# A change to a kernel

A Trainium2 kernel in Tile. Each change is traced through the code before it is run; then its result is given, and at the end why.

## The inputs

From the reference program:

~~~python
D_MODEL = 1024
BATCH = 1
SEQ = 512
DEPTH = 2
DEC_BATCH = 1
DEC_SEQ = 256
PAST_LEN = 128
HEAD_DIM = 64
N_ATT_HEADS = 8
D_ATT = N_ATT_HEADS * HEAD_DIM
D_CONV = D_MODEL - D_ATT
D_IN = 3 * D_ATT + 2 * D_CONV
CONV_KERNEL = 31
FFN_CONV_KERNEL = 3
D_FF = 2816
DILATED_PATTERNS = ((128, 1), (512, 4), (2048, 16))
N_BUCKETS = 32
REL_MAX_DIST = 1024
EPS = 1e-6
NEG = -1e30
ATT_SCALE = 1.0 / math.sqrt(HEAD_DIM)
kernel_name = "hybrid_dilated_conformer_encoder"
_drawn_inputs = setup_inputs
def setup_inputs(seed: int = 0) -> dict:
    key = jax.random.key(seed)
    ks = jax.random.split(key, 20)
    f32 = jnp.float32
    nrm = lambda k, shape, s: jax.random.normal(k, shape, f32) * s
    return {
        "x_prompt": nrm(ks[0], (BATCH, SEQ, D_MODEL), 1.0),
        "x_sample": nrm(ks[1], (DEC_BATCH, DEC_SEQ, D_MODEL), 1.0),
        "c_prompt": nrm(ks[2], (BATCH, D_MODEL), 1.0),
        "c_sample": nrm(ks[3], (DEC_BATCH, D_MODEL), 1.0),
        "rel_bias": nrm(ks[4], (N_BUCKETS, N_ATT_HEADS), 0.5),
        "norm1_g": 1.0 + nrm(ks[5], (DEPTH, D_MODEL), 0.05),
        "norm2_g": 1.0 + nrm(ks[6], (DEPTH, D_MODEL), 0.05),
        "w_ada": nrm(ks[7], (DEPTH, D_MODEL, 6 * D_MODEL), 0.5 * D_MODEL ** -0.5),
        "b_ada": nrm(ks[8], (DEPTH, 6 * D_MODEL), 0.02),
        "w_in": nrm(ks[9], (DEPTH, D_MODEL, D_IN), D_MODEL ** -0.5),
        "q_norm_g": 1.0 + nrm(ks[10], (DEPTH, HEAD_DIM), 0.05),
        "k_norm_g": 1.0 + nrm(ks[11], (DEPTH, HEAD_DIM), 0.05),
        "conv_dw_w": nrm(ks[12], (DEPTH, CONV_KERNEL, D_CONV), CONV_KERNEL ** -0.5),
        "conv_dw_b": nrm(ks[13], (DEPTH, D_CONV), 0.02),
        "conv_ln_g": 1.0 + nrm(ks[14], (DEPTH, D_CONV), 0.05),
        "conv_ln_b": nrm(ks[15], (DEPTH, D_CONV), 0.02),
        "w_out": nrm(ks[16], (DEPTH, D_MODEL, D_MODEL), D_MODEL ** -0.5),
        "w_up": nrm(ks[17], (DEPTH, D_MODEL, 2 * D_FF), D_MODEL ** -0.5),
        "ffn_dw_w": nrm(ks[18], (DEPTH, FFN_CONV_KERNEL, D_FF), FFN_CONV_KERNEL ** -0.5),
        "w_down": nrm(ks[19], (DEPTH, D_FF, D_MODEL), D_FF ** -0.5),
    }
def setup_inputs(seed=0):
    import zlib
    import numpy as np
    out = dict(_drawn_inputs(seed))
    spreads = {}
    factors = {'rel_bias': 3.025,
     'norm1_g': 4.844,
     'q_norm_g': 8.0,
     'k_norm_g': 8.0,
     'conv_dw_b': 8.0,
     'conv_ln_g': 4.951,
     'conv_ln_b': 8.0}
    for name, (base, spread) in spreads.items():
        noise = np.random.default_rng([zlib.crc32(name.encode()), seed]).standard_normal(out[name].shape)
        drawn = base * np.exp(spread * noise) if base else spread * noise
        out[name] = __import__('jax').numpy.asarray(drawn.astype(out[name].dtype))
    for name, factor in factors.items():
        out[name] = (out[name] * factor).astype(out[name].dtype)
    return out
~~~

## The kernel

This version passes the check below. Parts that the changes do not touch are left out, as marked.

~~~python
import heapq
import math
from contextlib import ExitStack
import numpy as np
import concourse.bass as bass
import concourse.tile as tile
from concourse import mybir
from concourse._compat import with_exitstack
from concourse.masks import make_identity
F32 = mybir.dt.float32
F32R = mybir.dt.float32r
AF = mybir.ActivationFunctionType
ALU = mybir.AluOpType
PSUM = bass.MemoryType.PSUM
P = 128
D = 1024
NT = 768
S0, S1 = 512, 256
GROUPS = ((0, S0), (S0, S1))
L = 2
KD = D // P
HD = 64
NH = 8
DFF = 2816
NF = DFF // P
TAPS = 31
PAD = TAPS // 2
OFF1 = S0 + PAD
UPW = NT + 3 * PAD
ACW = NT + PAD
EPS = 1e-6
BIG = 1e30
CHUNKS = (4, 4, 4, 4, 2, 4)
RAW = 5
ACT = 28
AR = 2
PAIRS = 4
ADA_MIX = (2, 20)
ADA_FFN = (2, 56)
RATES = (0.7, 0.7, 0.5, 0.8)
GAPS = (0.9, 0.9, 0.6)
AT_DELAY = (0.5, 2.5, 2.2, 2.0)
LN_DELAY = (1.6, 2.0, 1.6, 1.0)
QK_DELAY = (3.0, 2.5)
TILE_GAP = (0.8, 0.5)
SUM_DELAY = (1.0, 8.0)
SQ_DELAY = (0.0, 1.0)
LIVE = 5
NORM_ACT = True
@with_exitstack
def encoder(ctx: ExitStack, tc: tile.TileContext, xT, cT, rel_bias, onehot, nlog, wada, wadaT, wada_g2, bada,
            norm_g, wada0, w_in, qk_g, conv_w, conv_v, w_out, w_up, ffn_w, w_down, yT):
    nc = tc.nc
    ctx.enter_context(tc.manual_schedule())
    pool = lambda name, bufs, **k: ctx.enter_context(tc.tile_pool(name=name, bufs=bufs, **k))
    const = pool("const", 1)
    act = pool("act", ACT)
    wraw = pool("wraw", RAW)
    whl = pool("whl", PAIRS)
    att = pool("att", 4)
    small = pool("small", 6)
    psum = pool("psum", 8, space=PSUM)
    dram = pool("dram", 1, space=bass.MemoryType.DRAM)
    def at(name):
        return act.tile([P, NT], F32R, tag="act", name=name)
    def af(name):
        return act.tile([P, NT], F32, tag="act", name=name)
    def wide(name, w):
        return act.tile([P, w], F32, tag="wide", name=name, bufs=5)
    def bank(name):
        return psum.tile([P, 512], F32, tag="ps", name=name)
    busy = [0]
    def tmp(name, held=True):
        busy[0] += held
        return att.tile([P, 512], F32, tag="sp", name=name, bufs=6)
    def st(name, n):
        return small.tile([P, n], F32, tag=f"s{n}", name=name)
    clock = [0.0]
    seq = [0]
    due = []
    done = set()
    demand = {}
    side = {"gen": None, "gap": 1.0, "acc": 0.0}
    conv_bg = {"gen": None, "rate": 0.0, "acc": 0.0}
    def after(dt, fn):
        seq[0] += 1
        heapq.heappush(due, (clock[0] + dt, seq[0], fn))
    def run_due():
        while due and due[0][0] <= clock[0]:
            heapq.heappop(due)[2]()
    def conv_step(force=False):
        if conv_bg["gen"] is not None and (force or conv_bg["acc"] >= 0.86):
            conv_bg["acc"] -= 0.86
            if next(conv_bg["gen"], 0) == 0:
                conv_bg["gen"] = None
    def side_step():
        if side["gen"] is not None and next(side["gen"], 0) == 0:
            side["gen"] = None
    def tick(dt, main=True):
        clock[0] += dt
        run_due()
        if main:
            feed()
        if conv_bg["gen"] is not None:
            conv_bg["acc"] = min(conv_bg["acc"] + dt * conv_bg["rate"], 2.0)
            conv_step()
        if main and side["gen"] is not None:
            side["acc"] = min(side["acc"] + dt, 1.5 * side["gap"])
            if side["acc"] >= side["gap"]:
                side["acc"] -= side["gap"]
                side_step()
    def wait(*keys):
        for key in keys:
            while key not in done:
                if key in demand:
                    demand.pop(key)()
                elif due:
                    t, _, fn = heapq.heappop(due)
                    clock[0] = max(clock[0], t)
                    fn()
                elif side["gen"] is not None:
                    side_step()
                elif conv_bg["gen"] is not None:
                    conv_step(True)
                else:
                    raise RuntimeError(f"nothing left to emit for {key}")
    ident = const.tile([P, P], F32, name="ident")
    make_identity(nc, ident)
    ones = const.tile([P, 1], F32, name="ones")
    nc.vector.memset(ones, 1.0)
    mhalf = const.tile([P, 16], F32, name="mhalf")
    nc.vector.memset(mhalf, -0.5)
    sel = const.tile([P, 2], F32, name="sel")
# ... lines 134 to 137 left out
    def load_const(name, src):
        t = const.tile(list(src.shape), F32, name=name)
        nc.sync.dma_start(t, src)
        return t
    c_sb = load_const("c_sb", cT)
    sc = const.tile([P, KD, 32], F32, name="sc")
    nc.vector.memset(sc, 0.0)
    nc.scalar.activation(sc[:, :, 0:2], c_sb, AF.Silu)
    bada_sb = load_const("bada_sb", bada)
    ng_sb = load_const("ng_sb", norm_g)
    qkg_sb = load_const("qkg_sb", qk_g)
    x = [const.tile([P, NT], F32, name=f"x{j}") for j in range(KD)]
    for j in range(KD):
        nc.sync.dma_start(x[j], xT[:, j, :])
    stream = []
    def ada_items(l, kind, js):
        return [("a", l, kind, j, q) for j in js for q in range(2)]
    def layer_items(l):
        mix = [w_in[l, u] for u in range(20)]
        mix += [w_out[l, u] for u in range(8)]
        ff, u0, f = [], 0, 0
        pend = 0
        for n, nk in enumerate(CHUNKS):
            hold = nk if n == len(CHUNKS) - 1 else 1
            for i in range(nk):
                ff += [w_up[l, 2 * f], w_up[l, 2 * f + 1]]
                f += 1
                if i == hold - 1:
                    ff += [w_down[l, u0 + q] for q in range(pend)]
                    u0 += pend
            pend = nk
        ff += [w_down[l, u0 + q] for q in range(pend)]
        return [("w", a) for a in mix], [("w", a) for a in ff]
    def spread(items, extra, first, last):
        out, n = [], 0
        for i, it in enumerate(items):
            out.append(it)
            while n < len(extra) and i >= first + n * (last - first) / len(extra):
                out.append(extra[n])
                n += 1
        return out
    for l in range(L):
        mix, ff = layer_items(l)
        if l == 0:
            mix = spread(mix, ada_items(0, 2, range(KD // 2)) + ada_items(0, 1, range(KD)), *ADA_MIX)
        if l + 1 < L:
            late = [("d", l + 1, 8 * c + j) for c in (1, 0, 2, 4, 3, 5) for j in range(KD)]
            if l == 0:
                late = [("d", 0, 40 + j) for j in range(KD)] + late
            ff = spread(ff, late, *ADA_FFN)
        stream += mix + ff
    raws = [it[1] if it[0] == "w" else wada[it[3] + KD * (it[2] == 2), it[4]] if it[0] == "a" else wada_g2[it[2] - 40] if it[1] == 0 else wadaT[it[1] - 1, it[2]] for it in stream]
    loaded = []
    state = {"item": 0, "live": 0, "n": 0, "fed": 0.0, "hold": True}
    ready = []
    def load_ahead(n):
        while len(loaded) < min(len(raws), n):
            r = wraw.tile([P, 8 * P], F32, tag="raw", name=f"raw{len(loaded)}")
            nc.sync.dma_start(r, raws[len(loaded)])
            loaded.append(r)
    mod = [const.tile([P, 48, 2], F32, name=f"mod{l}") for l in range(L)]
    A = [const.tile([P, 2, KD, 2], F32, name=f"A{l}") for l in range(L)]
    opened = {}
    def ada_rows(ps, w, k0):
        for k in range(w.shape[1]):
            c = 32 * ((k0 + k) % 4)
            nc.tensor.matmul(ps[c:c + 32, :256], sc[:, k0 + k, :], w[:, k, :],
                             start=(k0 + k < 4), stop=(k0 + k >= 4), tile_position=(0, c))
        clock[0] += 0.13 * w.shape[1]
    def ada_columns(l, kind, j, ps):
        r = small.tile([P, 256], F32, tag="ar", name=f"ar{l}{kind}{j}", bufs=AR)
        nc.scalar.activation(r, ps[:, :256], AF.Copy)
        def second():
            p2 = bank(f"adb{l}{kind}{j}")
            cols = (8 + j, j) if kind == 0 else (32 + j, 24 + j) if kind == 1 else (16 + 2 * j, 17 + 2 * j)
            for i, c in enumerate(cols):
                nc.tensor.matmul(p2[:, 2 * i:2 * i + 2], r[:, i * P:(i + 1) * P], sel, start=True, stop=True)
            for i, c in enumerate(cols):
                nc.vector.tensor_scalar_add(mod[l][:, c, :], p2[:, 2 * i:2 * i + 2], bada_sb[:, l, c:c + 1])
            if kind < 2:
                nc.vector.tensor_scalar(A[l][:, kind, j, :], mod[l][:, cols[0], :], 1.0, ng_sb[:, l, kind, j:j + 1],
                                        op0=ALU.add, op1=ALU.mult)
            clock[0] += 0.4
            done.add(("mod", l, kind, j))
        after(0.8, second)
    def ada(l, kind, j, q, r):
        if q == 0:
            opened[l, kind, j] = bank(f"ada{l}{kind}{j}")
        ps = opened[l, kind, j]
        ada_rows(ps, r.rearrange("p (k n) -> p k n", k=4), 4 * q)
        if q == 1:
            ada_columns(l, kind, j, ps)
    rows = {}
    def condition_rows():
        for g in range(2):
            t = rows[g] = att.tile([P, 1024], F32, tag="PT", name=f"cr{g}", bufs=3)
            for b in range(2):
                p = bank(f"cr{g}{b}")
                for k in range(4):
                    nc.tensor.transpose(p[:, k * P:(k + 1) * P], sc[:, 4 * b + k, g:g + 1].to_broadcast([P, P]), ident)
                nc.scalar.activation(t[:, 512 * b:512 * b + 512], p, AF.Copy)
        rows["out"] = att.tile([P, 1024], F32, tag="PT", name="cro", bufs=3)
    def ada_dots(l, t, r):
        if not rows:
            condition_rows()
        for g in range(2):
            nc.vector.tensor_tensor_reduce(out=rows["out"], in0=r, in1=rows[g], op0=ALU.mult, op1=ALU.add, scale=1.0,
                                           scalar=0.0, accum_out=mod[l][:, t, g:g + 1])
        if t % 8 == 7:
            c = t // 8
            m = mod[l][:, 8 * c:8 * c + 8, :]
            nc.vector.tensor_tensor(m, m, bada_sb[:, l, 8 * c:8 * c + 8].unsqueeze(2).to_broadcast([P, 8, 2]), op=ALU.add)
            if c in (1, 4):
                h = c // 4
                nc.vector.scalar_tensor_tensor(A[l][:, h], m, 1.0, ng_sb[:, l, h].unsqueeze(2).to_broadcast([P, KD, 2]),
                                               op0=ALU.add, op1=ALU.mult)
            if c in (0, 3):
                for j in range(KD):
                    done.add(("mod", l, c // 3, j))
    def consume():
        i = state["item"]
        it = stream[i]
        state["item"] += 1
        load_ahead(i + RAW)
        r = loaded[i]
        state["fed"] = clock[0]
        if it[0] == "a":
            ada(*it[1:], r)
            return
        if it[0] == "d":
            ada_dots(*it[1:], r)
            return
        n = state["n"]
        state["n"] += 1
        state["live"] += 1
        hi = whl.tile([P, 8 * P], F32R, tag="hi", name=f"wh{n}")
        lo = whl.tile([P, 8 * P], F32R, tag="lo", name=f"wl{n}")
        nc.scalar.activation(hi, r, AF.Copy)
        if n < 3:
            (nc.gpsimd if n < 2 else nc.vector).tensor_tensor(lo, r, hi.bitcast(F32), op=ALU.subtract)
        else:
            nc.scalar.activation(lo, r, AF.Copy, scale=-1.0)
            nc.gpsimd.dma_start(out=lo, in_=r, accum_op=ALU.add)
        ready.append((hi, lo))
    def feed():
        if not state["hold"] and state["item"] < len(stream) and clock[0] - state["fed"] >= 1.3:
            if stream[state["item"]][0] != "w" or len(ready) < 2 and state["live"] < PAIRS:
                consume()
    def unit():
        while not ready:
            consume()
        return ready.pop(0)
    def release(n=1):
        state["live"] -= n
    def kslices(u):
        return [(u[0][:, k * P:(k + 1) * P], u[1][:, k * P:(k + 1) * P]) for k in range(8)]
    def three(ps, wh, wl, xh, xl, first, last):
        nc.tensor.matmul(ps, wl, xh, start=first, stop=False)
        nc.tensor.matmul(ps, wh, xl, start=False, stop=False)
        nc.tensor.matmul(ps, wh, xh, start=False, stop=last)
    def span(g):
        o, w = GROUPS[g]
        return slice(o, o + w)
    def product(units, xs, name, keys=None):
        out = [[], []]
        for g, (o, w) in enumerate(GROUPS):
            pss = [bank(f"{name}_{i}{g}")[:, :w] for i in range(len(units))]
            n = len(units[0])
            for k in range(n):
                if keys:
                    wait((*keys, k, g))
                for ps, u in zip(pss, units):
                    three(ps, *u[k], xs[k][0][:, span(g)], xs[k][1][:, span(g)], k == 0, k == n - 1)
                    tick(3 * (w / 2400 + 0.003))
            out[g] = pss
        return [[out[0][i], out[1][i]] for i in range(len(units))]
    def rowcast(r, n, name):
        p = bank(name)
        for i in range(n):
            nc.tensor.transpose(p[:, i * P:(i + 1) * P], r[:, i:i + 1].to_broadcast([P, P]), ident)
        return p
    def rstd(p, n, scale, name):
        v = st(name + "v", 16)
        nc.vector.tensor_scalar(v[:, :n], p, scale, EPS, op0=ALU.mult, op1=ALU.add)
        r = st(name + "r", 16)
        nc.gpsimd.tensor_tensor(r[:, :n], v[:, :n], mhalf[:, :n], op=ALU.pow)
        return r
    def square_sums(l, h, g, hs):
        o, w = GROUPS[g]
        n = w // P
        tag = f"{l}{h}{g}"
        held = {}
        def add(j):
            sq = tmp(f"sq{tag}{j}", False)
            nc.scalar.activation(sq[:, :w], x[j][:, span(g)], AF.Square)
            after(SQ_DELAY[1], lambda: gather(j, sq))
        def gather(j, sq):
            if j > 0:
                nc.vector.tensor_tensor(sq[:, :w], held["sq"][:, :w], sq[:, :w], op=ALU.add)
            held["sq"] = sq
            if j == KD - 1:
                after(SUM_DELAY[g], sums)
        def sums():
            p = bank(f"ns{tag}")
            for i in range(n):
                nc.tensor.matmul(p[:, i:i + 1], held["sq"][:, i * P:(i + 1) * P], ones, start=True, stop=True)
            clock[0] += 0.2 * n
            r = rstd(p[:, :n], n, 1.0 / D, f"n{tag}")
            after(0.9, lambda: cast(r))
        def cast(r):
            rb = rowcast(r, n, f"nb{tag}")
            clock[0] += 0.11 * n
            for j in range(KD):
                after(0.3 + TILE_GAP[g] * j, lambda j=j: tile_of(j, rb))
        def tile_of(j, rb):
            if hs[j] is None:
                hs[j] = (at(f"h{l}{h}_{j}h"), at(f"h{l}{h}_{j}l"))
            wait(("mod", l, h, j))
            modulate(l, h, j, (g,), hs[j], (rb[:, :w],), nc.gpsimd)
        return add
    def modulate(l, h, j, groups, h2, rb, lo_engine):
        parts = []
        for g, r in zip(groups, rb):
            w = GROUPS[g][1]
            t = tmp(f"t{l}{h}{j}{g}", False)[:, :w]
            nc.vector.tensor_tensor(t, x[j][:, span(g)], r, op=ALU.mult)
            nc.vector.tensor_scalar(t, t, A[l][:, h, j, g:g + 1], mod[l][:, 24 * h + j, g:g + 1], op0=ALU.mult, op1=ALU.add)
            parts.append((t, h2[0][:, span(g)], h2[1][:, span(g)]))
        for t, hi, lo in parts:
            nc.scalar.activation(hi, t, AF.Copy)
        for t, hi, lo in parts:
            lo_engine.tensor_tensor(lo, t, hi.bitcast(F32), op=ALU.subtract)
        for g in groups:
            done.add(("h", l, h, j, g))
    def accumulate(l, gate, ot, g, ps):
        nc.vector.scalar_tensor_tensor(x[ot][:, span(g)], ps, mod[l][:, gate + ot, g:g + 1], x[ot][:, span(g)],
                                       op0=ALU.mult, op1=ALU.add)
    def part(l, gate, xs, name):
        nk = len(xs)
        for q in range(nk):
            u = kslices(unit())
            for i in range(8 // nk):
                ot = q * (8 // nk) + i
                (ps,) = product([u[i * nk:(i + 1) * nk]], xs, f"{name}_{ot}")
                for g in range(2):
                    accumulate(l, gate, ot, g, ps[g])
            release()
    def last_part(l, gate, xs, name, nxt, need=None):
        us = []
        for g, (o, w) in enumerate(GROUPS):
# ... lines 388 to 404 left out
    def setup():
        c = {}
        c["qkg"] = qkg_sb
        c["cw"] = load_const("cw_sb", conv_w)
        c["cv"] = load_const("cv_sb", conv_v)
        c["fw"] = load_const("fw_sb", ffn_w)
        qs = const.tile([P, L], F32, name="qs_sb")
        nc.vector.tensor_scalar_mul(qs, c["qkg"][:, :, 0], -1.0 / math.sqrt(HD))
        c["qs"] = qs
        return c
    bt = dram.tile([NH, 1024], F32, name="bt")
    def bias_by_distance():
        rb_sb = const.tile([32, NH], F32, name="rb_sb")
        nc.sync.dma_start(rb_sb, rel_bias)
        for b in range(2):
# ... lines 420 to 422 left out
            nc.sync.dma_start(nl[:NH, :512], nlog[:, b * 512:(b + 1) * 512])
            def half(b=b, oh=oh, nl=nl):
                p = bank(f"bt{b}")
                nc.tensor.matmul(p[:NH, :], rb_sb, oh[:32, :512], start=True, stop=True)
                nc.vector.scalar_tensor_tensor(nl[:NH, :512], p[:NH, :], -1.0, nl[:NH, :512], op0=ALU.mult, op1=ALU.add)
                nc.sync.dma_start(bt[:, b * 512:(b + 1) * 512], nl[:NH, :512])
            after(12.0 + b, half)
    tables = []
    def bias_table(l, h):
        t = att.tile([P, 896], F32, tag="G", name=f"G{l}_{h}", bufs=3)
        a = bt[h:h + 1, :]
        nc.sync.dma_start(t, bass.AP(tensor=a.tensor, offset=a.offset, ap=[[1, P], [1, 896]]))
        tables.append(t)
    def backward(a):
        (ps, pn), (fs, fn) = a.ap
        return bass.AP(tensor=a.tensor, offset=a.offset + fs * (fn - 1), ap=[[ps, pn], [-fs, fn]])
    def mixer(l, K, hs, nxt):
        cat = [None] * KD
        up = [None] * 4
        acc = [None] * 4
# ... lines 443 to 445 left out
        key = ("h", l, 0)
        def gate_tile(i, pv, pg):
            up[i] = wide(f"up{l}_{i}", UPW)
            nc.gpsimd.memset(up[i][:, 0:PAD], 0.0)
            nc.gpsimd.memset(up[i][:, PAD + S0:OFF1 + PAD], 0.0)
            nc.gpsimd.memset(up[i][:, UPW - PAD:UPW], 0.0)
            for g, (o, w) in enumerate(GROUPS):
                sg = tmp(f"sg{l}{i}{g}", False)
                nc.scalar.activation(sg[:, :w], pg[g], AF.Sigmoid)
                o2 = PAD + (OFF1 if g else 0)
                nc.vector.tensor_tensor(up[i][:, o2:o2 + w], pv[g], sg[:, :w], op=ALU.mult)
            done.add(("up", i))
# ... lines 458 to 471 left out
        def mean(i):
            p = bank(f"lm{l}{i}")
            for c in range(6):
                o = c * P if c < 4 else OFF1 + (c - 4) * P
                nc.tensor.matmul(p[:, c:c + 1], acc[i][:, o:o + P], ones, start=True, stop=True)
            clock[0] += 1.1
            if i == 0:
                nc.vector.tensor_scalar_mul(mu[:, :6], p[:, :6], 1.0 / 512)
            else:
                nc.vector.scalar_tensor_tensor(mu[:, :6], p[:, :6], 1.0 / 512, mu[:, :6], op0=ALU.mult, op1=ALU.add)
            if i == 3:
                after(0.4, lambda: centre(0))
# ... lines 484 to 490 left out
            def one(i):
                if i < 4:
                    z = acc[i][:, o2:o2 + w]
                    nc.vector.tensor_tensor(z, z, mb[:, :w], op=ALU.subtract)
                    sq.append(tmp(f"ls{l}{g}{i}", False))
                    nc.scalar.activation(sq[i][:, :w], z, AF.Square)
                if i > 1:
                    nc.vector.tensor_tensor(sq[i - 1][:, :w], sq[i - 2][:, :w], sq[i - 1][:, :w], op=ALU.add)
                if i < 4:
                    after(LN_DELAY[0] * n / 4, lambda: one(i + 1))
                else:
                    after(LN_DELAY[1], lambda: variance(g, sq[3]))
            one(0)
        def variance(g, sq):
            o, w = GROUPS[g]
            n = w // P
            p2 = bank(f"lv{l}{g}")
            for a in range(n):
                nc.tensor.matmul(p2[:, a:a + 1], sq[:, a * P:(a + 1) * P], ones, start=True, stop=True)
            r = rstd(p2[:, :n], n, 1.0 / 512, f"lr{l}{g}")
            clock[0] += 0.2 * n
            if g == 0:
                after(0.5, lambda: centre(1))
            after(LN_DELAY[2], lambda: scale_shift(g, r))
        def scale_shift(g, r):
# ... lines 516 to 538 left out
            one(0)
        def tokens(hh, name, evacuate):
            us = [unit() for _ in range(2)]
            us = [(a.rearrange("p (k n) -> p k n", k=4), b.rearrange("p (k n) -> p k n", k=4)) for a, b in us]
# ... lines 543 to 551 left out
            release(2)
        def values(hh):
            for hp in (2 * hh, 2 * hh + 1):
                vt[hp] = af(f"v{l}_{hp}")
            def evacuate(pr, ps):
                for i in range(2):
                    nc.scalar.activation(vt[2 * hh + i][:, pr * 256:(pr + 1) * 256].rearrange("p (a n) -> p a n", a=2),
                                         ps.rearrange("p (a n) -> p a n", a=2)[:, :, i * P:(i + 1) * P], AF.Copy)
            tokens(hh, "v", evacuate)
            done.add(("v", hh))
        def qk(hh, t):
            dst = (qT, kT)[t]
            for hp in (2 * hh, 2 * hh + 1):
                dst[hp] = af(f"{'qk'[t]}T{l}_{hp}")
            gain = K["qs"][:, l:l + 1] if t == 0 else K["qkg"][:, l, 1:2]
            def evacuate(pr, ps):
# ... lines 568 to 571 left out
                def moments():
                    ss = st(f"hs{tag}", 16)
                    nc.vector.tensor_reduce(out=ss[:, :8], in_=heads(sq), op=ALU.add, axis=mybir.AxisListType.X)
                    busy[0] -= 1
                    r = rstd(ss[:, :8], 8, 1.0 / HD, f"hr{tag}")
                    after(QK_DELAY[0], lambda: scale(r))
                def scale(r):
                    qn = tmp(f"hn{tag}")
                    nc.vector.tensor_tensor(heads(qn), heads(ps), r[:, :8].unsqueeze(2).to_broadcast([P, 8, HD]), op=ALU.mult)
                    after(QK_DELAY[1], lambda: turn(qn))
# ... lines 582 to 596 left out
        def attention():
# ... lines 598 to 607 left out
            def start(n):
# ... lines 609 to 618 left out
                den = small.tile([P, 1], F32, tag="den", name=f"den{tag}")
                def soft():
                    sp = hold["sp"] = tmp(f"sp{tag}")
                    G = tables[base + 2 * hp + s]
                    c0 = 384 - P * i
                    nc.vector.tensor_tensor_reduce(out=sp[:, :w], in0=ps[:, :w], in1=backward(G[:, 896 - c0 - w:896 - c0]),
                                                   op0=ALU.add, op1=ALU.min, scale=1.0, scalar=3e38, accum_out=nm)
                    nc.scalar.activation(sp[:, :w], sp[:, :w], AF.Exp, scale=-1.0, bias=nm, accum_out=den)
                    if last[2 * hp + s] == n and 2 * hp + s + 3 < NH:
                        bias_table(l, 2 * hp + s + 3)
                    after(AT_DELAY[1], normal)
                def normal():
                    sp = hold["sp"]
                    nc.vector.reciprocal(den, den)
                    if NORM_ACT:
                        nc.scalar.activation(sp[:, :w], sp[:, :w], AF.Copy, scale=den)
                    else:
                        nc.vector.tensor_scalar_mul(sp[:, :w], sp[:, :w], den)
                    after(AT_DELAY[2], turn)
                def turn():
                    sp = hold["sp"]
                    busy[0] -= 1
                    if qi == 0:
                        pts[hp, g, qh, s] = att.tile([P, 4, 256], F32, tag="PT", name=f"PT{tag}", bufs=3)
                    PT = pts[hp, g, qh, s]
# ... lines 644 to 651 left out
                def values_():
# ... lines 653 to 663 left out
                    nc.scalar.activation(hi[:, sl], po[:, :256], AF.Copy)
                    nc.vector.tensor_tensor(lo[:, sl], po[:, :256], hi[:, sl].bitcast(F32), op=ALU.subtract)
                    if g == 1:
                        done.add(("att", hp))
                live[0] += 1
                tick(0.86 * w / 512, False)
                after(AT_DELAY[0], soft)
            for n, (hp, g, qh, s, qi) in enumerate(steps):
                while not {("q", hp // 2), ("k", hp // 2), ("v", (hp - 1) // 2 if hp else 0)} <= done or live[0] >= LIVE or busy[0] > 3:
                    yield 1
                start(n)
                yield 1
        for k in list(done):
            if k[0] in ("up", "q", "k", "v", "att", "conv"):
                done.discard(k)
        conv_bg["gen"] = conv_taps()
        conv_bg["rate"] = RATES[0]
        if l == 0:
            us = [kslices(ready.pop(0)) for _ in range(3)]
            ada_first(1)
            r = [[bank(f"c0_{i}{g}")[:, :w] for g, (o, w) in enumerate(GROUPS)] for i in range(3)]
            for k in range(KD):
                if k + 2 < KD:
                    ada_first(k + 2)
                else:
                    state["hold"] = False
                if k + 1 < KD:
                    after(0.3, lambda k=k: first_tile(k + 1, rb0))
                wait((*key, k, 1))
                for i in range(3):
                    for g, (o, w) in enumerate(GROUPS):
                        three(r[i][g], *us[i][k], hs[k][0][:, span(g)], hs[k][1][:, span(g)], k == 0, k == KD - 1)
                        tick(3 * (w / 2400 + 0.003))
            release(3)
            gate_tile(0, r[0], r[1])
            pv = r[2]
            (pg,) = product([kslices(unit())], hs, f"c{l}_1")
            release()
            gate_tile(1, pv, pg)
            after(4.0, bias_by_distance)
        else:
            us = [kslices(unit()) for _ in range(2)]
            r = product(us, hs, f"c{l}_0", key)
            release(2)
            gate_tile(0, *r)
        for i in range(2 - l, 4):
            (pv,) = product([kslices(unit())], hs, f"cv{l}_{i}")
            release()
            (pg,) = product([kslices(unit())], hs, f"cg{l}_{i}")
            release()
            gate_tile(i, pv, pg)
        conv_bg["rate"] = RATES[1]
        values(0)
        qk(0, 0)
        qk(0, 1)
        side["gen"] = attention()
        conv_bg["rate"] = RATES[2]
        side["gap"] = GAPS[0]
        qk(1, 0)
# ... lines 723 to 725 left out
        side["gap"] = GAPS[2]
        wait(("att", 0), ("att", 1))
        part(l, 16, cat[0:2], f"pa{l}")
        wait(("att", 2), ("att", 3))
        conv_bg["rate"] = RATES[3]
        part(l, 16, cat[2:4], f"pb{l}")
        wait(("conv", 0))
        last_part(l, 16, cat, f"pc{l}", nxt, "conv")
    def ffn(l, K, hs, nxt):
        key = ("h", l, 1)
        def hidden(f, ua, ug):
            gc = af(f"gc{l}_{f}")
            hi, lo = at(f"hh{l}_{f}"), at(f"hl{l}_{f}")
            for g, (o, w) in enumerate(GROUPS):
                z = gc[:, o:o + w]
                w0, w1, w2 = (K["fw"][:, l, f, t:t + 1] for t in range(3))
                nc.scalar.activation(z, ug[g], AF.Copy, scale=w1)
                nc.vector.scalar_tensor_tensor(z[:, 1:], ug[g][:, :w - 1], w0, z[:, 1:], op0=ALU.mult, op1=ALU.add)
                nc.vector.scalar_tensor_tensor(z[:, :w - 1], ug[g][:, 1:], w2, z[:, :w - 1], op0=ALU.mult, op1=ALU.add)
                nc.scalar.activation(z, z, AF.Gelu_apprx_tanh)
                nc.vector.tensor_tensor(z, ua[g], z, op=ALU.mult)
            nc.scalar.activation(hi, gc, AF.Copy)
            nc.gpsimd.tensor_tensor(lo, gc, hi.bitcast(F32), op=ALU.subtract)
            return hi, lo
        f = 0
        pend = []
        for n, nk in enumerate(CHUNKS):
            hold = nk if n == len(CHUNKS) - 1 else 1
            hid = []
            for i in range(nk):
                if f == 0:
                    us = [kslices(unit()) for _ in range(2)]
                    a, g = product(us, hs, f"u{l}_{f}", key)
                    release(2)
                else:
                    (a,) = product([kslices(unit())], hs, f"a{l}_{f}")
                    release()
                    (g,) = product([kslices(unit())], hs, f"g{l}_{f}")
                    release()
                hid.append(hidden(f, a, g))
                f += 1
                if i == hold - 1 and pend:
                    part(l, 40, pend, f"pd{l}_{n}")
            pend = hid
        last_part(l, 40, pend, f"pe{l}", nxt)
    first = []
    def load_first(n):
        while len(first) < min(KD, n):
            j = len(first)
            parts = []
            for q, (k0, k1) in enumerate(((0, 3), (3, 6), (6, 8))):
                t = af(f"ad0{j}{q}").rearrange("p (k n) -> p k n", k=3)
                nc.sync.dma_start(t[:, :k1 - k0, :], wada0[j, k0:k1].rearrange("k p n -> p k n"))
                parts.append((t[:, :k1 - k0, :], k0))
            first.append(parts)
    def ada_first(j):
        load_first(j + 5)
        ps = bank(f"ada00{j}")
        for t, k0 in first[j]:
            ada_rows(ps, t, k0)
        ada_columns(0, 0, j, ps)
    load_first(1)
    load_ahead(3)
    load_first(5)
    load_ahead(RAW)
    hs = [None] * KD
    def first_norm():
        sq = None
        for j in range(KD):
            t = af(f"sq{j}")
            nc.scalar.activation(t, x[j], AF.Square)
            if sq is not None:
                nc.vector.tensor_tensor(t, sq, t, op=ALU.add)
            sq = t
        p = bank("ns00")
        for i in range(6):
            nc.tensor.matmul(p[:, i:i + 1], sq[:, i * P:(i + 1) * P], ones, start=True, stop=True)
        r = rstd(p[:, :6], 6, 1.0 / D, "n00")
        ada_first(0)
        rb = af("rb0")
        for g, (o, w) in enumerate(GROUPS):
            pb = rowcast(r[:, 4 * g:4 * g + w // P], w // P, f"nb00{g}")
            nc.vector.tensor_copy(rb[:, span(g)], pb[:, :w])
        return rb
    def first_tile(j, rb):
        wait(("mod", 0, 0, j))
        hs[j] = (at(f"h00_{j}h"), at(f"h00_{j}l"))
        modulate(0, 0, j, range(2), hs[j], [rb[:, span(g)] for g in range(2)], nc.vector)
    rb0 = first_norm()
    consume()
    first_tile(0, rb0)
    for _ in range(2):
        consume()
    K = setup()
    for l in range(L):
        h2 = [None] * KD
        mixer(l, K, hs, (l, 1, h2))
        h3 = [None] * KD
        ffn(l, K, h2, (l + 1, 0, h3) if l + 1 < L else None)
        hs = h3
def _bucket(rel):
    n = -rel
    half = 16
    ret = (n < 0).astype(np.int32) * half
    n = np.abs(n)
    max_exact = half // 2
    large = max_exact + (np.log(np.maximum(n, 1) / max_exact) / np.log(1024 / max_exact)
                         * (half - max_exact)).astype(np.int32)
    large = np.minimum(large, half - 1)
    return (ret + np.where(n < max_exact, n, large)).astype(np.int32)
def _distance_constants():
    d = 511 - np.arange(1024)
    onehot = np.zeros((32, 1024), np.float32)
    onehot[_bucket(d), np.arange(1024)] = 1.0
    count = np.zeros(1024, np.int64)
    for window, dil in ((128, 1), (512, 4), (2048, 16)):
        count += (d % dil == 0) & (np.abs(d) <= (window // (2 * dil)) * dil)
    nlog = np.where(count > 0, -np.log(np.maximum(count, 1)), BIG).astype(np.float32)
    return onehot, np.ascontiguousarray(np.broadcast_to(nlog, (NH, 1024)))
def _tiles(w, nk, nn):
    l, k, n = w.shape
    w = w.reshape(l, k // (P * nk), nk, P, n // nn, nn)
    return np.ascontiguousarray(w.transpose(0, 4, 1, 3, 2, 5)).reshape(l, n // nn, k // (P * nk), P, nk * nn)
def _parts(w, chunks):
    out, k0 = [], 0
    for nk in chunks:
        no = 8 // nk
        c = w[:, k0 * P:(k0 + nk) * P].reshape(L, nk, P, nk, no, P)
        out.append(c.transpose(0, 3, 2, 4, 1, 5).reshape(L, nk, P, 8 * P))
        k0 += nk
    return np.ascontiguousarray(np.concatenate(out, 1))
def _layout(i):
    f = {k: np.asarray(v) for k, v in i.items()}
    xs = np.concatenate([f["x_prompt"][0], f["x_sample"][0]], 0)
    cs = np.concatenate([f["c_prompt"], f["c_sample"]], 0)
    onehot, nlog = _distance_constants()
# ... lines 862 to 865 left out
    tok = _tiles(w_in[:, :, :1536], 4, 256)
    half = lambda t, hh: [tok[:, 2 * t + hh, q] for q in range(2)]
    order = [feat[:, 12 + i + 4 * s] for i in range(4) for s in range(2)]
    order += half(2, 0) + half(0, 0) + half(1, 0) + half(0, 1) + half(1, 1) + half(2, 1)
    w_up = _tiles(f["w_up"], 8, P).reshape(L, 2, NF, P, 8 * P).transpose(0, 2, 1, 3, 4).reshape(L, 2 * NF, P, 8 * P)
    wa = f["w_ada"].reshape(L, 2, 4, P, 6, KD, P)
    wa = wa[0]
# ... lines 873 to 897 left out
def kernel(**inputs):
# ... lines 899 to 902 left out
    for name, a in _layout(inputs).items():
        arrays[f"in_{name}"] = a
        args.append(nc.dram_tensor(f"in_{name}", a.shape, mybir.dt.from_np(a.dtype), kind="ExternalInput").ap())
    args.append(nc.dram_tensor("out_y", (P, KD, NT), F32, kind="ExternalOutput").ap())
# ... lines 907 to 912 left out
~~~

## The check

Each version is built for the chip and then run in the instruction-level simulator with its race detector on. The run must end, and the outputs must be finite and agree with the reference within bounds. A version can fail by a data race, a semaphore race, a deadlock, NaN or inf, wrong values, a read of memory that it has not written, or a refusal by the build. The simulator fills memory that was never written with NaN and refuses most reads of bytes that still belong to an earlier tile. Tile gives a tile its slot at its first write; tiles of one tag take their slots in the order in which the code first writes them, while other ready work may be reordered; a deadlock over slots is found when the kernel is built.

## Change 1, to the kernel above

~~~diff
--- before.py
+++ after.py
@@ -32,11 +32,15 @@
 BIG = 1e30
 CHUNKS = (4, 4, 4, 4, 2, 4)
 RAW = 5
-ACT = 28
+ACT = 29
+HALF = NT // 2
+SEVEN = (3, 1)
+SUMS_FROM = (8, 0)
+SUMS_RATE = (0.6, 0.8)
 AR = 2
 PAIRS = 4
 ADA_MIX = (2, 20)
-ADA_FFN = (2, 56)
+ADA_FFN = (1, 29)
 RATES = (0.7, 0.7, 0.5, 0.8)
 GAPS = (0.9, 0.9, 0.6)
 AT_DELAY = (0.5, 2.5, 2.2, 2.0)
@@ -65,8 +69,8 @@
         return act.tile([P, NT], F32R, tag="act", name=name)
     def af(name):
         return act.tile([P, NT], F32, tag="act", name=name)
-    def wide(name, w):
-        return act.tile([P, w], F32, tag="wide", name=name, bufs=5)
+    def wide(name, w, kind=F32):
+        return act.tile([P, w], kind, tag="wide", name=name, bufs=5)
     def bank(name):
         return psum.tile([P, 512], F32, tag="ps", name=name)
     busy = [0]
@@ -160,14 +164,18 @@
         for n, nk in enumerate(CHUNKS):
             hold = nk if n == len(CHUNKS) - 1 else 1
             for i in range(nk):
-                ff += [w_up[l, 2 * f], w_up[l, 2 * f + 1]]
+                ups = [w_up[l, 2 * f], w_up[l, 2 * f + 1]]
+                if n < SEVEN[l]:
+                    ff += [("w", a) for a in ups]
+                else:
+                    ff += [("A", ups[0]), ("G", ups[1]), ("S", None), ("B", None), ("R", None)]
                 f += 1
                 if i == hold - 1:
-                    ff += [w_down[l, u0 + q] for q in range(pend)]
+                    ff += [("w", w_down[l, u0 + q]) for q in range(pend)]
                     u0 += pend
             pend = nk
-        ff += [w_down[l, u0 + q] for q in range(pend)]
-        return [("w", a) for a in mix], [("w", a) for a in ff]
+        ff += [("w", w_down[l, u0 + q]) for q in range(pend)]
+        return [("w", a) for a in mix], ff
     def spread(items, extra, first, last):
         out, n = [], 0
         for i, it in enumerate(items):
@@ -186,15 +194,29 @@
                 late = [("d", 0, 40 + j) for j in range(KD)] + late
             ff = spread(ff, late, *ADA_FFN)
         stream += mix + ff
-    raws = [it[1] if it[0] == "w" else wada[it[3] + KD * (it[2] == 2), it[4]] if it[0] == "a" else wada_g2[it[2] - 40] if it[1] == 0 else wadaT[it[1] - 1, it[2]] for it in stream]
+    def source(it):
+        if it[0] == "a":
+            return wada[it[3] + KD * (it[2] == 2), it[4]]
+        if it[0] == "d":
+            return wada_g2[it[2] - 40] if it[1] == 0 else wadaT[it[1] - 1, it[2]]
+        return it[1]
     loaded = []
-    state = {"item": 0, "live": 0, "n": 0, "fed": 0.0, "hold": True}
+    state = {"item": 0, "live": 0, "n": 0, "fed": 0.0, "hold": True, "raws": 0}
     ready = []
-    def load_ahead(n):
-        while len(loaded) < min(len(raws), n):
+    held = {}
+    def load_ahead(most=RAW):
+        while len(loaded) < len(stream):
+            it = stream[len(loaded)]
+            sums = any(a[0] in "AGSBR" for a in stream[state["item"]:len(loaded) + 1])
+            if it[0] in "SBR":
+                loaded.append(None)
+                continue
+            if state["raws"] >= min(most, RAW - sums):
+                return
             r = wraw.tile([P, 8 * P], F32, tag="raw", name=f"raw{len(loaded)}")
-            nc.sync.dma_start(r, raws[len(loaded)])
+            nc.sync.dma_start(r, source(it))
             loaded.append(r)
+            state["raws"] += 1
     mod = [const.tile([P, 48, 2], F32, name=f"mod{l}") for l in range(L)]
     A = [const.tile([P, 2, KD, 2], F32, name=f"A{l}") for l in range(L)]
     opened = {}
@@ -257,31 +279,62 @@
     def consume():
         i = state["item"]
         it = stream[i]
+        load_ahead()
         state["item"] += 1
-        load_ahead(i + RAW)
         r = loaded[i]
         state["fed"] = clock[0]
-        if it[0] == "a":
-            ada(*it[1:], r)
+        if it[0] in "ad":
+            (ada if it[0] == "a" else ada_dots)(*it[1:], r)
+        elif it[0] == "G":
+            held["g"] = r
             return
-        if it[0] == "d":
-            ada_dots(*it[1:], r)
-            return
-        n = state["n"]
-        state["n"] += 1
-        state["live"] += 1
-        hi = whl.tile([P, 8 * P], F32R, tag="hi", name=f"wh{n}")
-        lo = whl.tile([P, 8 * P], F32R, tag="lo", name=f"wl{n}")
+        else:
+            n = state["n"]
+            state["n"] += 1
+            state["live"] += 1
+            hi = whl.tile([P, 8 * P], F32R, tag="hi", name=f"wh{n}")
+            lo = whl.tile([P, 8 * P], F32R, tag="lo", name=f"wl{n}")
+            {"w": whole, "A": first_block, "S": sums, "B": last_block, "R": differences}[it[0]](n, r, hi, lo)
+            ready.append((hi, lo))
+            if it[0] in "AS":
+                return
+            if it[0] == "B":
+                return
+            if it[0] == "R":
+                state["raws"] -= 2
+        state["raws"] -= 1
+        load_ahead()
+    def whole(n, r, hi, lo):
         nc.scalar.activation(hi, r, AF.Copy)
         if n < 3:
             (nc.gpsimd if n < 2 else nc.vector).tensor_tensor(lo, r, hi.bitcast(F32), op=ALU.subtract)
         else:
             nc.scalar.activation(lo, r, AF.Copy, scale=-1.0)
             nc.gpsimd.dma_start(out=lo, in_=r, accum_op=ALU.add)
-        ready.append((hi, lo))
+    def first_block(n, r, hi, lo):
+        held["a"] = r
+        whole(n, r, hi, lo)
+    def split(hi, lo, r):
+        nc.scalar.activation(hi, r, AF.Copy)
+        nc.vector.tensor_tensor(lo, r, hi.bitcast(F32), op=ALU.subtract)
+    def sums(n, r, hi, lo):
+        a, g = held["a"], held["g"]
+        s = held["s"] = wraw.tile([P, 8 * P], F32, tag="raw", name=f"sum{n}")
+        state["raws"] += 1
+        nc.vector.tensor_tensor(s[:, :512], g[:, :512], g[:, 512:], op=ALU.add)
+        nc.vector.tensor_tensor(s[:, 512:], s[:, :512], a[:, :512], op=ALU.subtract)
+        split(hi, lo, s)
+    def last_block(n, r, hi, lo):
+        split(hi[:, :512], lo[:, :512], held["g"][:, 512:])
+    def differences(n, r, hi, lo):
+        a, g, s = held["a"], held["g"], held["s"]
+        nc.vector.tensor_tensor(g[:, :512], a[:, :512], g[:, :512], op=ALU.subtract)
+        nc.vector.tensor_tensor(g[:, 512:], a[:, 512:], s[:, 512:], op=ALU.subtract)
+        split(hi, lo, g)
     def feed():
         if not state["hold"] and state["item"] < len(stream) and clock[0] - state["fed"] >= 1.3:
-            if stream[state["item"]][0] != "w" or len(ready) < 2 and state["live"] < PAIRS:
+            kind = stream[state["item"]][0]
+            if kind in "adG" or state["live"] < PAIRS and len(ready) < (2 if kind == "w" else 3):
                 consume()
     def unit():
         while not ready:
@@ -747,22 +800,140 @@
             nc.scalar.activation(hi, gc, AF.Copy)
             nc.gpsimd.tensor_tensor(lo, gc, hi.bitcast(F32), op=ALU.subtract)
             return hi, lo
+        blocks = {}
+        def column(k, c):
+            sl = slice(c * HALF, (c + 1) * HALF)
+            return hs[k][0][:, sl], hs[k][1][:, sl]
+        def token_sums():
+            def home(i):
+                if i < 5:
+                    return wide(f"ts{l}_{i}", NT, F32R)
+                if i < 8:
+                    return att.tile([P, NT], F32R, tag="G", name=f"ts{l}_{i}", bufs=3)
+                if i < 11:
+                    return att.tile([P, NT], F32R, tag="PT", name=f"ts{l}_{i}", bufs=3)
+                return at(f"ts{l}_{i}")
+            def keep(i, k, t):
+                b = home(4 * i + k)
+                hi, lo = b[:, :HALF], b[:, HALF:]
+                blocks[i, k] = (hi, lo)
+                nc.scalar.activation(hi, t, AF.Copy)
+                nc.vector.tensor_tensor(lo, t, hi.bitcast(F32), op=ALU.subtract)
+            def minus(p, q, name):
+                t, u = (tmp(f"{c}{name}", False)[:, :HALF] for c in "tu")
+                nc.vector.tensor_tensor(t, p[0].bitcast(F32), q[0].bitcast(F32), op=ALU.subtract)
+                yield 1
+                nc.vector.tensor_tensor(u, p[1].bitcast(F32), q[1].bitcast(F32), op=ALU.subtract)
+                yield 1
+                nc.vector.tensor_tensor(t, t, u, op=ALU.add)
+                yield 1
+                return t
+            for k in range(4):
+                t = yield from minus(column(k, 1), column(k, 0), f"s1{l}{k}")
+                keep(0, k, t)
+                yield 1
+                p = column(k + 4, 1)
+                u = tmp(f"s2{l}{k}", False)[:, :HALF]
+                nc.vector.tensor_tensor(u, p[0].bitcast(F32), t, op=ALU.subtract)
+                yield 1
+                nc.vector.tensor_tensor(u, u, p[1].bitcast(F32), op=ALU.add)
+                yield 1
+                keep(1, k, u)
+                yield 1
+            while any(it[0] == "d" for it in stream[state["item"]:]):
+                yield 1
+            for k in range(4):
+                t = yield from minus(column(k + 4, 1), column(k, 1), f"s3{l}{k}")
+                keep(2, k, t)
+                yield 1
+        def last_sums():
+            for k in range(4):
+                t, u = (tmp(f"{c}4{l}{k}", False)[:, :HALF] for c in "tu")
+                p, q, to = column(k + 4, 0), blocks[1, k], column(k, 1)
+                nc.vector.tensor_tensor(t, p[0].bitcast(F32), q[0].bitcast(F32), op=ALU.subtract)
+                nc.vector.tensor_tensor(u, p[1].bitcast(F32), q[1].bitcast(F32), op=ALU.subtract)
+                nc.vector.tensor_tensor(t, t, u, op=ALU.add)
+                nc.scalar.activation(to[0], t, AF.Copy)
+                nc.vector.tensor_tensor(to[1], t, to[0].bitcast(F32), op=ALU.subtract)
+        def seven(f):
+            tag = f"{l}_{f}"
+            def add(ps, u, half, xs, first):
+                for k in range(4):
+                    b = slice((4 * half + k) * P, (4 * half + k + 1) * P)
+                    for m, (p, q) in enumerate(((1, 0), (0, 1), (0, 0))):
+                        nc.tensor.matmul(ps, u[p][:, b], xs[k][q], start=first and k == 0 and m == 0, stop=k == 3 and m == 2,
+                                         skip_group_check=True)
+                    tick(3 * (HALF / 2400 + 0.003))
+            b11, b21, b22 = ([column(k + 4 * i, c) for k in range(4)] for i, c in ((0, 0), (1, 0), (1, 1)))
+            t1, t2, t3 = ([blocks[i, k] for k in range(4)] for i in range(3))
+            t4 = [column(k, 1) for k in range(4)]
+            left, right = slice(0, HALF), slice(HALF, NT)
+            V, S = nc.vector, nc.scalar
+            X, Y, Z = (bank(f"{c}{tag}")[:, :HALF] for c in "xyz")
+            ua = unit()
+            add(X, ua, 0, b11, True)
+            av = af(f"av{tag}")
+            S.activation(av[:, left], X, AF.Copy)
+            add(Y, ua, 1, b21, True)
+            release()
+            V.tensor_tensor(av[:, left], Y, av[:, left], op=ALU.add)
+            us = unit()
+            add(X, us, 1, t2, False)
+            S.activation(av[:, right], X, AF.Copy)
+            add(Z, us, 0, t1, True)
+            release()
+            ub = unit()
+            ur = unit()
+            add(X, ur, 0, t3, False)
+            gv = af(f"gv{tag}")
+            S.activation(gv[:, left], X, AF.Copy)
+            V.tensor_tensor(gv[:, right], Z, gv[:, left], op=ALU.add)
+            add(Y, ub, 0, t4, True)
+            release()
+            V.tensor_tensor(gv[:, left], Y, gv[:, left], op=ALU.add)
+            add(Z, ur, 1, b22, False)
+            release()
+            V.tensor_tensor(av[:, right], Z, av[:, right], op=ALU.add)
+            w0, w1, w2 = (K["fw"][:, l, f, t:t + 1] for t in range(3))
+            zs = []
+            for g, (o, w) in enumerate(GROUPS):
+                z = tmp(f"gz{tag}{g}", False)[:, :w]
+                zs.append(z)
+                S.activation(z, gv[:, o:o + w], AF.Copy, scale=w1)
+                V.scalar_tensor_tensor(z[:, 1:], gv[:, o:o + w - 1], w0, z[:, 1:], op0=ALU.mult, op1=ALU.add)
+                V.scalar_tensor_tensor(z[:, :w - 1], gv[:, o + 1:o + w], w2, z[:, :w - 1], op0=ALU.mult, op1=ALU.add)
+                S.activation(z, z, AF.Gelu_apprx_tanh)
+            for z, (o, w) in zip(zs, GROUPS):
+                V.tensor_tensor(av[:, o:o + w], av[:, o:o + w], z, op=ALU.mult)
+            hi, lo = at(f"hh{tag}"), at(f"hl{tag}")
+            S.activation(hi, av, AF.Copy)
+            nc.gpsimd.tensor_tensor(lo, av, hi.bitcast(F32), op=ALU.subtract)
+            return hi, lo
         f = 0
         pend = []
         for n, nk in enumerate(CHUNKS):
             hold = nk if n == len(CHUNKS) - 1 else 1
             hid = []
+            if n == SEVEN[l]:
+                while conv_bg["gen"] is not None:
+                    conv_step(True)
+                last_sums()
             for i in range(nk):
-                if f == 0:
-                    us = [kslices(unit()) for _ in range(2)]
-                    a, g = product(us, hs, f"u{l}_{f}", key)
-                    release(2)
+                if f == SUMS_FROM[l]:
+                    conv_bg.update(gen=token_sums(), rate=SUMS_RATE[l], acc=0.0)
+                if n >= SEVEN[l]:
+                    hid.append(seven(f))
                 else:
-                    (a,) = product([kslices(unit())], hs, f"a{l}_{f}")
-                    release()
-                    (g,) = product([kslices(unit())], hs, f"g{l}_{f}")
-                    release()
-                hid.append(hidden(f, a, g))
+                    if f == 0:
+                        us = [kslices(unit()) for _ in range(2)]
+                        a, g = product(us, hs, f"u{l}_{f}", key)
+                        release(2)
+                    else:
+                        (a,) = product([kslices(unit())], hs, f"a{l}_{f}")
+                        release()
+                        (g,) = product([kslices(unit())], hs, f"g{l}_{f}")
+                        release()
+                    hid.append(hidden(f, a, g))
                 f += 1
                 if i == hold - 1 and pend:
                     part(l, 40, pend, f"pd{l}_{n}")
@@ -787,7 +958,7 @@
     load_first(1)
     load_ahead(3)
     load_first(5)
-    load_ahead(RAW)
+    load_ahead()
     hs = [None] * KD
     def first_norm():
         sq = None
~~~

### Trace

1. The diff, in order.
 - Constants: `ACT` 28→29; `HALF`=384; `SEVEN`, `SUMS_FROM=(8, 0)`, `SUMS_RATE`; `ADA_FFN` (2,56)→(1,29).
 - `wide` takes a dtype (tag "wide", 5 slots).
 - `layer_items`: late up-projection pairs become A, G, S, B, R items.
 - `source`, `load_ahead`: raw tiles (tag "raw", 5 slots) are counted in `state["raws"]`.
 - `consume` dispatches to `whole`, `first_block`, `sums`, `last_block`, `differences` (tags "raw", "hi", "lo"). `feed` has new limits.
 - `ffn`: `token_sums` (tags wide, G, PT, act, sp), `last_sums` (overwrites `column(k, 1)`), `seven` (three banks; av, gv, hi, lo in act), and the loop that starts the generator through `conv_bg`.
 - The setup call becomes `load_ahead()`.

2. Algebra. Are the seven products right? With a0, a1, g0, g1 as weight blocks: s = g0+g1 and s−a0; `differences` gives a0−g0 and a1−(s−a0). Token blocks: T1 = B12−B11, T2 = B22−T1, T3 = B22−B12, T4' = B21−T2. X holds P1, then P1+P6, then P1+P6+P7; Z holds P5, then P5+P3; Y holds P2, then A22·T4'. av left = P1+P2, av right = P1+P6+P5+P3, gv right = U3+P5, gv left = U3+A22·T4'. This is the Winograd form with consistent signs, so the values close.

3. PSUM. X is read by `S.activation(av[:, right], X, ...)` between matmuls, and the next `add(X, ur, 0, t3, False)` has no start. Per the Trainium skill's PSUM page, a matmul without `first_mm` adds where the bit is set, VectorE and ScalarE accesses do not change the bits, and a synchronised read mid-group is allowed. Each of X, Y, Z has its own bank, so no other group's start clears its bits. Closed. Each VectorE add there has one PSUM input.

4. Half-written weights. `last_block` writes only `hi[:, :512]`, `lo[:, :512]`. Its unit is `ub`, used by `add(Y, ub, 0, t4, True)`, which reads b = k*P to (k+1)*P for k 0..3, columns 0..511. Nothing unwritten is read.

5. Raw slots. Can S lack a slot? While an AGSBR item lies in the window, loads stop at `RAW - sums` = 4; S then makes 5. R subtracts 2 and then 1, covering a, g and s. A run a, g, a', g', s holds five, and B and R need only a, g, s, so they proceed and free three. In `consume`, the parameterless `load_ahead` loads item i first: with A at the head, nothing older is counted. No cycle.

6. Pairs. `feed` keeps live below 4; in `seven`, ua and us are released before ub and ur are taken, and A, S, B, R arrive in that order. `unit` loops over G, which adds nothing to ready, and then reaches S. Closed.

7. Does the drain loop `while conv_bg["gen"] is not None` end? In layer 0, `token_sums` spins while a "d" remains in the stream. Before chunk 3 come 24 up items and 8 down items, 32 units. The last of 56 extras lies at 1+55·28/56 = 28.5, so after item 29. All 32 units have been consumed when n == 3, therefore no "d" is left. Layer 1 has none. The same wait keeps `ts` tiles 8..10 (tag PT) behind the last use of `rows`, which holds all three PT slots. Closed.

8. act slots. hs takes 16, ts_11 takes 1. With pend of four, i = 0: 8 more, plus av and gv, 27; gv is done before hi is written, so lo makes 28. Last chunk, i = 3: 17+4+6+2 = 29; hi and lo can follow because the last `seven` has finished its matmuls on hs. No stall shows here. ts tiles of 3072 bytes fit wide (813·4), G (896·4) and PT (1024·4).

9. `last_sums` overwrites `column(k, 1)`. T3 reads B12 and B22 earlier, in the drained generator; afterwards `seven` uses B11, B21, B22 and the new T4'. The order closes.

10. Who has written the bytes that `token_sums` reads when it starts? `column(k, 1)` covers tokens 384..767, which needs group 0 (0..511) and group 1 (512..767) of hs[k]. `token_sums` contains no `wait` on ("h", l, 1, k, g). Layer 0 starts at f = 8, after the keyed product at f = 0 has waited for every k and both g. Closed for layer 0.

11. Layer 1 starts at `f == SUMS_FROM[1]` = 0, before the product with `key`. That product runs g = 0 first and waits only for (key, k, 0). Each tick is 3·(512/2400+0.003) ≈ 0.649; at rate 0.8, acc goes 0.519, 1.038. The second tick (k = 0, second unit, g = 0) exceeds 0.86, and `conv_step` emits the first `minus`: `nc.vector.tensor_tensor(t, p[0].bitcast(F32), q[0].bitcast(F32), ...)`, reading hs[0][0][:, 384:768].

12. Has group 1 of tile 0 been emitted by then, about 1.3 after the product begins? For group 1, `gather` comes 1.0 after `add`, `sums` a further `SUM_DELAY[1]` = 8.0 after the last gather, `cast` 0.9 later, `tile_of(0)` 0.3 later: over 10 after the last square. The body of `last_part` is partly left out, but a last square of x needs its final accumulate there, and the printed delays come after it. The keyed wait for g = 1 in `product` also expects these tiles to arrive during f = 0. For group 0, waits could pop `due` and jump the clock, but its tiles were due far earlier (`SUM_DELAY[0]` = 1.0), with about 8·4·0.329 ≈ 10.5 of group-1 products in `last_part` if it holds four tiles.

13. So the subtraction stands in the code before `modulate` writes columns 512..767 of h11_0h. A tracked dependency can only order a read after earlier-coded writes; the later write becomes a write after this read. The slot was taken by the group 0 write, and the remaining columns hold an earlier act tile's bytes. The following steps do the same for lo, and within the 16 ticks of g = 0 about nine steps run, reaching tile 1.

14. Forecast. Weight sums, banks and slots close. The fault is the layer 1 start of `token_sums`, which reads group 1 columns of h2 before any code has written them; it is met on every schedule, since emission order fixes it, and a stale-byte read stops the simulator before values are compared. The only doubt is the omitted part of `last_part`.

Verdict before the run: it reads memory that it has not written, or goes out of bounds (chance of passing: 10 in 100).

### Result

The version read memory that it had not written, or went out of bounds.

~~~text
RuntimeError: Attempt to read data for sbuf tensor h11_0h_12442 (id: 1469) accessed memory that's potentially conflicting with
  - h10_4h_9010 (line 69, id: 1057)
~~~

## Trying a fix

Steps 10 to 13 found this: the read tensor h11_0h is hs[0][0] in layer 1, and h10_4h is the earlier tile in its slot. The sums must start after the keyed product; starting at f = 1 supplies that without a `wait` inside a generator.

~~~diff
--- before.py
+++ after.py
@@ -36,5 +36,5 @@
 HALF = NT // 2
 SEVEN = (3, 1)
-SUMS_FROM = (8, 0)
+SUMS_FROM = (8, 1)
 SUMS_RATE = (0.6, 0.8)
 AR = 2
~~~

The f = 0 product waits for every k and both groups, so all hs columns are coded before `token_sums` starts. Three up-projection pairs remain before chunk 1: about 47 clock units, at rate 0.8 some 43 of 44 generator steps, and the drain loop emits the rest. No slot total grows. The remaining risk is layer 1's unrun part: slot order in its `seven` calls, or values outside the bounds. Chance of passing: 83 in 100.

The patched version passed the check.

The run confirms that starting after f = 0 removes the fault; the patched version was not run on a chip. The patch cures it: the `token_sums` reads are now coded after both groups' writes. It gives up the overlap of the sums with layer 1's f = 0 product. Layer 0, which starts at f = 8, needs no mending. The "must" of the try is stricter than the fault asks: each read needs only the writes of the columns that it reads to be coded before it, and the start at f = 1 is one way to give that. The 43 of 44 steps recount correctly; the pass does not test that split.

## Why change 1 failed

Tile tracks accesses as instructions are traced, so a read cannot be ordered behind a write that is coded later. Before the change, `ffn` read hs first through the product with `key`, which waits for (k, g) before using that group. `token_sums` has no such wait, and `column(k, 1)` crosses both groups. A chip would be harmed (not run): by the code, the token sums would use old contents.

The trace in hindsight. The forecast before the change was right. Steps 11 to 13 decided it: the start at f = 0, the second tick at 1.038 against 0.86, and group 1's write coded later. Recounted: 0.649 per tick; 16 · 0.519 / 0.86 gives nine steps, and with seven yields per k that reaches tile 1; 32 units and extra position 28.5 in step 7. Step 6 is wrong in that `feed` keeps live below 4: it tests live before it consumes, so live can reach 4, which is the number of pairs, and the step's conclusion stands. Step 12 leaned on the omitted `last_part`, where "if it holds four tiles" is a guess; the result settles that group 1 was not yet written. The pass of the patched version settles that the algebra, raw slots, PSUM use and tag counts of steps 2 to 9 meet the check; no chip run tests them.

To carry over. When a background generator has no waits of its own, check for each of its steps that the writes of all the columns it reads are already in the code when that step is emitted. A keyed product beside it vouches only for the tiles and groups it has waited for so far.
